# A change to a kernel

A Trainium2 kernel in raw Bass. Each change is traced through the code before it is run; then its result is given, and at the end why.

## The inputs

From the reference program:

~~~python
D_MODEL = 1024
BATCH = 1
SEQ = 1024
DEPTH = 1
DEC_BATCH = 8
DEC_SEQ = 16
PAST_LEN = 512
CHUNK = 64
Q_BLOCK = 128
EPS = 1e-6
NEG = -1e30
A_HEADS = 8
A_HEAD_DIM = 64
A_WIDTH = A_HEADS * A_HEAD_DIM
FOX_FORGET_BIAS = 2.0
B_HEADS = 4
B_QK_DIM = 128
B_V_DIM = 128
B_WIDTH = B_HEADS * B_V_DIM
MLSTM_FORGET_BIAS = 3.0
P_HEADS = 8
P_KEYS = 128
P_EXPERTS = P_KEYS * P_KEYS
P_KEY_DIM = 128
P_HALF = P_KEY_DIM // 2
P_TOPK = 16
P_BLOCK = 256
IN_SIZES = (A_WIDTH, A_WIDTH, A_WIDTH, A_HEADS,
            B_HEADS * B_QK_DIM, B_HEADS * B_QK_DIM, B_WIDTH, B_HEADS, B_HEADS, B_WIDTH,
            D_MODEL, D_MODEL)
IN_WIDTH = 3 * A_WIDTH + A_HEADS + 2 * B_HEADS * B_QK_DIM + 2 * B_WIDTH + 2 * B_HEADS + 2 * D_MODEL
kernel_name = "fox_mlstm_peer_streaming_encoder_step"
~~~

The reference program's inputs, by name, type and shape:

~~~text
x_prompt: float32 [1, 1024, 1024]
x_sample: float32 [8, 16, 1024]
c_prompt: float32 [1, 1024]
c_sample: float32 [8, 1024]
cache_k: float32 [1, 8, 512, 8, 64]
cache_v: float32 [1, 8, 512, 8, 64]
cache_logf: float32 [1, 8, 512, 8]
state_C: float32 [1, 8, 4, 128, 128]
state_n: float32 [1, 8, 4, 128]
state_m: float32 [1, 8, 4]
w_mod: float32 [1, 1024, 6144]
b_mod: float32 [1, 6144]
g_norm1: float32 [1, 1024]
g_norm2: float32 [1, 1024]
w_in: float32 [1, 1024, 5648]
b_in: float32 [1, 5648]
g_qa: float32 [1, 8, 64]
g_ka: float32 [1, 8, 64]
g_hb: float32 [1, 4, 128]
w_pa: float32 [1, 512, 1024]
w_pb: float32 [1, 512, 1024]
w_o: float32 [1, 1024, 1024]
w_pq: float32 [1, 1024, 1024]
sub_keys: float32 [1, 8, 2, 128, 64]
expert_u: float32 [1, 16384, 1024]
expert_v: float32 [1, 16384, 1024]
~~~

## The kernel

This version passes the check below. Parts that the changes do not touch are left out, as marked.

~~~python
from contextlib import ExitStack
import numpy as np
import concourse.bass as bass
from concourse import mybir
from concourse.alu_op_type import AluOpType as ALU
ACT = mybir.ActivationFunctionType
AX = mybir.AxisListType
F32 = mybir.dt.float32
U32 = mybir.dt.uint32
P = 128
D = 1024
KD = D // P
# ... lines 13 to 16 left out
NT = T // P
# ... lines 18 to 20 left out
FIRST = 3
# ... lines 22 to 26 left out
PH, PK, PHALF, TOPK = 8, 128, 64, 16
# ... lines 28 to 31 left out
class Steps:
    def __init__(self, eng, sem, base=0):
        self.eng, self.sem, self.base, self.n = eng, sem, base, 0
# ... lines 35 to 38 left out
    def settle(self):
        self.eng.wait_ge(self.sem, self.base + self.n)
class Mem:
# ... lines 42 to 44 left out
    def clear(self):
        n = 0
        while n < len(self.signals):
# ... lines 48 to 50 left out
            self.nc.gpsimd.sem_clear(range(self.signals[n], self.signals[e] + 1))
            n = e + 1
    def sb(self, name, shape, dt=F32):
        return self.ctx.enter_context(self.nc.sbuf_tensor(name, shape, dt))
    def ps(self, name, shape):
        return self.ctx.enter_context(self.nc.psum_tensor(name, shape, F32))
    def sem(self, name):
        handle = self.ctx.enter_context(self.nc.semaphore(name))
        self.signals.append(handle.num)
        return handle
# ... lines 61 to 77 left out
def phase_modulation(nc, io, modT, A1, A2, ident):
    NG, BPG, RING = 12, 4, 4
    NS = NB + 1
    with ExitStack() as ctx:
# ... lines 82 to 88 left out
        row = m.sb("mod_rows", [P, 2, BPG * P])
# ... lines 90 to 112 left out
        def _(pool):
            pool.memset(row[:, :, :], 0.0).then_inc(rows_zeroed, 1)
        @block.scalar
        def _(act):
# ... lines 117 to 119 left out
            with act.Fori(0, NG // RING) as i:
                for j in range(RING):
# ... lines 122 to 124 left out
                    act.activation(row[0:NS, e, :], ps[0:NS, e, :], ACT.Copy).then_inc(row_ready[e], 1)
        @block.tensor
        def _(pe):
            pe.wait_ge(silu_ready, 1)
            with pe.Fori(0, NG // RING) as i:
                for j in range(RING):
# ... lines 131 to 138 left out
                    for q in range(BPG):
                        mm = pe.transpose(ps_t[:, e, q * P:(q + 1) * P], row[:, e, q * P:(q + 1) * P], ident)
                    mm.then_inc(turned[e], 1)
        @block.vector
        def _(dve):
# ... lines 144 to 146 left out
            with dve.Fori(0, NG // 2) as i:
                for e in range(2):
                    dve.wait_ge(turned[e], i + 2)
                    first = (i * 2 + e) * BPG
                    dve.tensor_tensor(modT[:, bass.ds(first, BPG), :],
                                      ps_t[:, e, :].rearrange("p (q s) -> p q s", s=P)[:, :, 0:NS],
                                      b[:, bass.ds(first, BPG)].unsqueeze(2).to_broadcast([P, BPG, NS]),
# ... lines 154 to 156 left out
            for n, (A, blk) in enumerate(((A1, MOD_SCALE1), (A2, MOD_SCALE2))):
                dve.scalar_tensor_tensor(A[:, :, :], modT[:, blk:blk + KD, :], 1.0,
                                         g12[:, n, :].unsqueeze(2).to_broadcast([P, KD, NS]),
                                         ALU.add, ALU.mult).then_inc(scaled, 1)
            dve.wait_ge(scaled, 2)
def phase_norm(nc, io, tag, src, dst, load, ones, A, modT, shift_blk, chunks=NC):
    prompt = min(chunks * TC, SEQ)
    with ExitStack() as ctx:
# ... lines 165 to 209 left out
        def _(dve):
            for c in range(chunks):
                dve.wait_ge(summed, c + 1)
                dve.tensor_scalar(rs[:, cut[c]], ps[:, c, 0:TC], 1.0 / D, EPS, ALU.mult, ALU.add).then_inc(mean_ready, 1)
            for c in range(chunks):
                dve.wait_ge(root_ready, c + 1)
                dve.reciprocal(rs[:, cut[c]], rs[:, cut[c]]).then_inc(inv_ready, 1)
# ... lines 217 to 219 left out
                dve.tensor_tensor(dst[:, :, cut[c]], src[:, :, cut[c]],
                                  rs[:, cut[c]].unsqueeze(1).to_broadcast([P, KD, TC]), ALU.mult).then_inc(normed, 1)
# ... lines 222 to 224 left out
            for k in range(KD):
                own = dst[:, k, SEQ:T].rearrange("p (b l) -> p b l", l=LS)
                dve.tensor_tensor(own, own, A[:, k, 1:NB + 1].unsqueeze(2).to_broadcast([P, NB, LS]),
                                  ALU.mult).then_inc(sample_scaled, 1)
            for k in range(KD):
                own = dst[:, k, SEQ:T].rearrange("p (b l) -> p b l", l=LS)
                dve.wait_ge(sample_scaled, k + 1)
                dve.tensor_tensor(own, own, modT[:, shift_blk + k, 1:NB + 1].unsqueeze(2).to_broadcast([P, NB, LS]),
                                  ALU.add).then_inc(sample_done, 1)
            dve.wait_ge(sample_done, KD)
def phase_project(nc, io, tag, first_blk, hT, qk, value_rows):
    NR = len(value_rows)
    with ExitStack() as ctx:
# ... lines 238 to 259 left out
        def _(act):
            act.dma_start(bb[:, :], io["b_blk"]).then_inc(b_loaded, 16)
            for r, (n, _) in enumerate(value_rows):
                act.dma_start(br[:, r, :], io["b_row"][n:n + 1, :].to_broadcast([P, 512])).then_inc(b_loaded, 16)
# ... lines 264 to 309 left out
def phase_gates(nc, io, hT, gates, va):
    with ExitStack() as ctx:
# ... lines 312 to 318 left out
        stored = m.sem("new_v_stored")
        block = ctx.enter_context(nc.Block())
        @block.sync
        def _(sp):
            sp.dma_start(bg[:, :], io["b_gate"]).then_inc(loaded, 16)
            sp.dma_start(wg[:, :, :], io["w_gate"]).then_inc(loaded, 16)
            sp.dma_start(io["new_v"], va[:, :, :]).then_inc(stored, 16)
            sp.wait_ge(stored, 16)
# ... lines 327 to 342 left out
def phase_head_norm(nc, io, qk, gqk, pair_ones):
    with ExitStack() as ctx:
# ... lines 345 to 355 left out
        stored = m.sem("new_k_stored")
        block = ctx.enter_context(nc.Block())
        @block.sync
        def _(sp):
# ... lines 360 to 362 left out
            sp.dma_start(io["new_kT"], qk[:, 4:8, :]).then_inc(stored, 16)
            sp.wait_ge(stored, 16)
# ... lines 365 to 403 left out
def phase_forget(nc, io, gates, lf, negF, negFc, negFn):
    with ExitStack() as ctx:
# ... lines 406 to 415 left out
        stored = m.sem("logf_stored")
        block = ctx.enter_context(nc.Block())
        @block.sync
        def _(sp):
            sp.dma_start(clf[:, :], io["cache_logfT"]).then_inc(cache_loaded, 16)
            sp.wait_ge(lf_ready, 1)
            sp.dma_start(io["new_logfT"], lf[0:AH, :]).then_inc(stored, 16)
            sp.wait_ge(stored, 16)
# ... lines 424 to 431 left out
        def _(dve):
# ... lines 433 to 437 left out
            s.settle()
# ... lines 439 to 443 left out
            s.settle()
# ... lines 445 to 448 left out
            s.settle()
def phase_attend_prompt(nc, io, qk, va, negF, haT, ident, causal, head_rows):
    U = 2 * NPT
    BATCH = [(u % NPT) // 4 + 1 for u in range(U)]
    FIRST = [sum(BATCH[:u]) for u in range(U)]
    NBATCH = sum(BATCH)
    with ExitStack() as ctx:
# ... lines 456 to 487 left out
        def _(act):
            with act.Fori(0, 4) as p:
                act.wait_ge(out_ready, p * U + 1)
                act.activation(vp[:, :, :], va[:, 0:NPT, bass.ds(p * P, P)], ACT.Copy).then_inc(staged_v, 1)
                for u in range(U):
# ... lines 493 to 499 left out
                    act.activation(prob[:, u % 2, 0:w], prob[:, u % 2, 0:w], ACT.Copy,
                                   scale=rinv[:, u % 2:u % 2 + 1]).then_inc(prob_ready, 1)
        @block.tensor
        def _(pe):
            with pe.Fori(0, 4) as p:
                def scores(u):
                    hh, t = divmod(u, NPT)
                    if u >= 2:
                        pe.wait_ge(exp_done, p * U + u - 1)
                    rows = slice(hh * AD, (hh + 1) * AD)
                    for lo in range(0, (t + 1) * P, 512):
                        n = min(512, (t + 1) * P - lo)
                        last = lo + n == (t + 1) * P
                        pe.matmul(ps_s[:, u % 2, lo:lo + n], qp[rows, t * P:(t + 1) * P], kp[rows, lo:lo + n],
                                  start=True, stop=False)
                        mm = pe.matmul(ps_s[:, u % 2, lo:lo + n], sel[:, hh, :], negF[:, lo:lo + n],
                                       start=False, stop=not last)
                    mm = pe.matmul(ps_s[:, u % 2, t * P:(t + 1) * P], ident, causal, start=False, stop=True)
                    mm.then_inc(scores_ready, 1)
# ... lines 519 to 521 left out
                scores(0)
                for u in range(U):
                    if u + 1 < U:
                        scores(u + 1)
# ... lines 526 to 546 left out
        def _(dve):
            with dve.Fori(0, 4) as p:
                dve.wait_ge(out_ready, p * U + 1)
                blk = lambda first: qk[:, bass.ds(p + first, 1), 0:SEQ].rearrange("p o t -> p (o t)")
# ... lines 551 to 557 left out
                for u in range(U):
                    hh, t = divmod(u, NPT)
                    dve.wait_ge(exp_done, p * U + u + 1)
                    dve.reciprocal(rinv[:, u % 2:u % 2 + 1], rsum[:, u % 2:u % 2 + 1]).then_inc(rinv_ready, 1)
# ... lines 562 to 573 left out
def phase_attend_streams(nc, io, qk, va, negFc, negFn, haT, spare, ident, stream_rows):
    W = PAST + P
    NP = AH // 2
    with ExitStack() as ctx:
# ... lines 578 to 610 left out
                sp.dma_start(vc[:, j, :, :], io["cache_v"][j]).then_inc(v_loaded[j], 16)
            with sp.Fori(0, NB // 2 - 1) as i:
                for j in range(2):
                    sp.wait_ge(scores_ready, i * 2 + (j + 2))
                    sp.dma_start(kc[:, j, :, :], io["cache_kT"][i * 2 + (j + 2)]).then_inc(k_loaded[j], 16)
                    sp.wait_ge(out_ready, i * 2 + (j + 2))
                    sp.dma_start(vc[:, j, :, :], io["cache_v"][i * 2 + (j + 2)]).then_inc(v_loaded[j], 16)
        @block.gpsimd
        def _(pool):
            pool.memset(qbd[:, :, :], 0.0).then_inc(zeroed, 1)
        @block.scalar
        def _(act):
            with act.Fori(0, NB // 2) as i:
                for j in range(2):
                    act.wait_ge(nmax_ready, i * 2 + (j + 1))
                    act.wait_ge(turned, i * 2 + (j + 1))
                    act.activation(prob[:, j, :], ps_s[:, j, 0:W], ACT.Exp, bias=nmax[:, j:j + 1],
# ... lines 628 to 638 stand in the diff
                pe.matmul(ps_s[:, j, 0:PAST], stream_rows[0:AH, :], negFc[:, bass.ds(b * PAST, PAST)], start=False, stop=True)
                for n in range(NP):
                    pe.matmul(ps_s[:, j, PAST:W], qbd[:, j, n * P:(n + 1) * P], qk[:, 4 + n, SEQ:T], start=(n == 0), stop=False)
                pe.matmul(ps_s[:, j, PAST:W], stream_rows[0:AH, :], negFn[:, :], start=False, stop=False)
                pe.matmul(ps_s[:, j, PAST:W], ident, masks[:, bass.ds(b, 1), :].rearrange("p o t -> p (o t)"),
                          start=False, stop=True).then_inc(scores_ready, 1)
            def values(i, j):
                pe.wait_ge(prob_ready, i * 2 + (j + 1))
                pe.wait_ge(probT_ready, i * 2 + (j + 1))
                for k in range(5):
                    mm = pe.transpose(ps_t[:, k * P:(k + 1) * P], prob[:, j, k * P:(k + 1) * P], ident)
                mm.then_inc(turned, 1)
                pe.wait_ge(v_loaded[j], i * 16 + 16)
                pe.wait_ge(probT_ready, i * 2 + (j + 2))
                pe.wait_ge(out_taken, i * 4 + (2 * j + 1))
                for n in range(NP):
                    for k in range(5):
                        v = vc[:, j, k, n * P:(n + 1) * P] if k < 4 else va[:, NT - 1, n * P:(n + 1) * P]
                        mm = pe.matmul(ps_o[:, n, :], v, probT[:, k, n * 2 * LS:(n + 1) * 2 * LS],
# ... lines 658 to 664 stand in the diff
                scores(i + 1, 0)
                values(i, 1)
            scores(NB // 2 - 1, 1)
            values(NB // 2 - 1, 0)
            values(NB // 2 - 1, 1)
        @block.vector
        def _(dve):
            def place_q(i, j):
                for hh in range(2):
                    rows = slice(hh * AD, (hh + 1) * AD)
                    dve.tensor_scalar(qbd[rows, j, :].rearrange("p (n c) -> p n c", n=NP)[:, :, hh * LS:(hh + 1) * LS],
                                      qk[rows, 0:NP, bass.ds(i * (2 * LS) + (j * LS + SEQ), LS)], AD ** -0.5, None,
                                      ALU.mult).then_inc(q_placed[j], 1)
            def stream(i, j, more):
                dve.wait_ge(scores_ready, i * 2 + (j + 2))
                dve.tensor_reduce(nmax[:, j:j + 1], ps_s[:, j, 0:W], AX.X, ALU.max, negate=True).then_inc(nmax_ready, 1)
                dve.wait_ge(exp_done, i * 2 + (j + 2))
                dve.reciprocal(rinv[:, j:j + 1], rsum[:, j:j + 1]).then_inc(rinv_ready, 1)
# ... lines 683 to 702 left out
def phase_mlstm_rows(nc, io, gates, lf, rows, cols):
    with ExitStack() as ctx:
# ... lines 705 to 719 left out
        stored = m.sem("m_stored")
# ... lines 721 to 724 left out
        def _(sp):
# ... lines 726 to 729 left out
            sp.dma_start(io["new_mT"], m_out[:, :]).then_inc(stored, 16)
            sp.wait_ge(stored, 16)
        @block.vector
        def _(dve):
# ... lines 734 to 738 left out
            s.settle()
            s.did(dve.tensor_tensor_scan(b[:, :], scan_rows[:, 0, :], lf4[:, :], 0.0, ALU.mult, ALU.add))
            s.settle()
            s.did(dve.tensor_tensor(u[:, :], u[:, :], b[:, :], ALU.subtract))
            s.did(dve.tensor_copy(start[:, :], scan_rows[:, 1, :]))
            s.settle()
            s.did(dve.tensor_copy(chunks(start)[:, 1:NPT, 0:1], chunks(b)[:, 0:NPT - 1, P - 1:P]))
            s.did(dve.tensor_copy(d1[:, :], u[:, :]))
            s.settle()
            s.did(dve.tensor_tensor(streams(d1)[:, :, 0:1], streams(u)[:, :, 0:1], m0s[:, :].unsqueeze(2), ALU.max))
            s.settle()
            s.did(dve.tensor_tensor_scan(M[:, :], start[:, :], d1[:, :], 0.0, ALU.add, ALU.max))
            s.settle()
            s.did(dve.scalar_tensor_tensor(neg_m[:, :], b[:, :], -1.0, M[:, :], ALU.mult, ALU.subtract))
            s.did(dve.tensor_scalar(rows[:, 0, :], M[:, :], -1.0, None, ALU.mult))
            s.did(dve.tensor_tensor(chunks(u_end), chunks(u), chunks(M)[:, :, P - 1:P].to_broadcast([BH, NPT, P]), ALU.subtract))
            s.did(dve.tensor_tensor(streams(u_end), streams(u), streams(M)[:, :, LS - 1:LS].to_broadcast([BH, NB, LS]), ALU.subtract))
            s.settle()
# ... lines 757 to 759 left out
            s.settle()
            s.did(dve.tensor_tensor(chunks(rows[:, 1, :]), m0p[:, :].unsqueeze(2).to_broadcast([BH, NPT, P]), chunks(M), ALU.subtract))
            s.did(dve.tensor_tensor(streams(rows[:, 1, :]), m0s[:, :].unsqueeze(2).to_broadcast([BH, NB, LS]), streams(M), ALU.subtract))
            s.settle()
# ... lines 764 to 788 left out
def phase_mlstm(nc, io, qk, kb, vb, rows, cols, hbT, ident, causalT, head_rows):
# ... lines 790 to 792 left out
    with ExitStack() as ctx:
# ... lines 794 to 841 left out
        stored = m.credited("state_stored")
# ... lines 843 to 847 left out
        def _(sp):
# ... lines 849 to 852 left out
            with sp.Fori(0, BH) as h:
                sp.wait_ge(stored, h * 32 + 1)
                sp.dma_start(Cs[:, :, :], io["state_C"][h]).then_inc(cs_loaded, 16)
                sp.wait_ge(state_ready, h * NPT + NPT)
                sp.dma_start(io["new_C_prompt"][h], C[:, :]).then_inc(stored, 16)
                sp.wait_ge(cs_ready, h * NB + NB)
                sp.dma_start(io["new_C_sample"][h], Cs[:, :, :]).then_inc(stored, 16)
            sp.wait_ge(stored, BH * 32 + 1)
# ... lines 861 to 866 left out
        def _(act):
            with act.Fori(0, BH) as h:
                for t in range(NT):
# ... lines 870 to 877 left out
                    if t >= 1:
                        act.wait_ge(num_ready, h * NT + t)
                        act.activation(hb[:, t - 1, :], ps_n[:, (t - 1) % 2, 0:V1], ACT.Copy).then_inc(num_taken, 1)
                act.wait_ge(num_ready, h * NT + NT)
                act.activation(hb[:, NT - 1, :], ps_n[:, (NT - 1) % 2, 0:V1], ACT.Copy).then_inc(num_taken, 1)
# ... lines 883 to 889 left out
        def _(pe):
            pe.wait_ge(consts_loaded, 64)
            with pe.Fori(0, BH) as h:
                def scores(t):
                    tok = slice(t * P, (t + 1) * P)
                    if t >= 2:
                        pe.wait_ge(at_ready, h * NT + t - 1)
                        pe.wait_ge(ws_ready, h * NT + t - 1)
                    pe.matmul(ps_a[:, t % 2, 0:P], sel[:, :], rows[:, 0, tok], start=True, stop=False)
                    pe.matmul(ps_a[:, t % 2, 0:P], ident, causalT if t < NPT else smT[:, :], start=False, stop=True)
                    pe.matmul(ps_a[:, t % 2, P:2 * P], sel[:, :], rows[:, 1, tok], start=True, stop=True)
                    pe.matmul(ps_a[:, t % 2, 2 * P:3 * P], kT[:, tok], q_of(h, tok), start=True, stop=True).then_inc(a_ready, 1)
                pe.wait_ge(staged, h * 3 + 3)
                scores(0)
                for t in range(NT):
                    if t + 1 < NT:
                        scores(t + 1)
# ... lines 907 to 940 left out
        def _(dve):
            dve.wait_ge(consts_loaded, 64)
            with dve.Fori(0, BH) as h:
# ... lines 944 to 946 left out
                dve.wait_ge(stored, h * 32 + 1)
                dve.memset(C[:, :], 0.0).then_inc(staged, 1)
                for t in range(NT):
# ... lines 950 to 954 left out
                    if t == NT - 1:
                        s.n += 1
                        s.settle()
                        dve.tensor_tensor(kwm[:, :, :], kw[:, t % 2, :].unsqueeze(1).to_broadcast([P, NB, P]),
                                          own_rows[:, :].unsqueeze(2).to_broadcast([P, NB, P]), ALU.mult).then_inc(kw_ready, 1)
# ... lines 960 to 964 left out
                    if t == NT - 1:
                        s.n += 1
                        s.settle()
                        dve.tensor_tensor(qm[:, :, :], qa[:, t % 2, :].unsqueeze(1).to_broadcast([P, NB, P]), own[:, :, :],
# ... lines 969 to 983 left out
                s.settle()
                s.did(dve.tensor_tensor(den[:, :], den[:, :], cols[:, 2, :, bass.ds(h, 1)].rearrange("p t o -> p (t o)"), ALU.max))
                s.settle()
                s.did(dve.reciprocal(den[:, :], den[:, :]))
                s.settle()
                assert s.n == DONE
                dve.tensor_tensor(hb[:, :, 0:BD], hb[:, :, 0:BD], den[:, :].unsqueeze(2).to_broadcast([P, NT, BD]),
# ... lines 991 to 996 left out
                dve.tensor_tensor(hb[:, :, 0:BD], hb[:, :, 0:BD], inv[:, :].unsqueeze(2).to_broadcast([P, NT, BD]),
# ... lines 998 to 1137 left out
def phase_turn(nc, x1T, h2T, modT, ident, x1_rows, h2_rows, g2_rows):
    with ExitStack() as ctx:
        m = Mem(nc, ctx)
        gate = m.sb("gate_tiles", [P, 2, KD, P])
        row = m.sb("row_ring", [P, 4, D])
        ps = m.ps("ps_turn", [P, 4, D])
# ... lines 1144 to 1146 left out
        stored = m.sems("row_stored", 4)
# ... lines 1148 to 1153 left out
        for n, (_, to) in enumerate(units):
# ... lines 1155 to 1157 left out
        def _(pool):
            pool.tensor_copy(gate[:, 0], modT[:, MOD_GATE2:MOD_GATE2 + KD, 0:1].to_broadcast([P, KD, P])).then_inc(gate_ready, 1)
            for b in range(NB):
                pool.tensor_copy(gate[:, 1, :, b * LS:(b + 1) * LS],
                                 modT[:, MOD_GATE2:MOD_GATE2 + KD, 1 + b:2 + b].to_broadcast([P, KD, LS])).then_inc(gate_ready, 1)
# ... lines 1163 to 1172 left out
        def take(eng, n, copy):
# ... lines 1174 to 1176 left out
            if n >= 4:
                eng.wait_ge(stored[n % 4], 16 * until[n - 4])
            copy(n).then_inc(row_ready, 1)
        @block.vector
        def _(dve):
            for n in range(0, len(units), 2):
                take(dve, n, lambda n: dve.tensor_copy(row[:, n % 4, :], ps[:, n % 4, :]))
        @block.scalar
        def _(act):
            for n in range(1, len(units), 2):
                take(act, n, lambda n: act.activation(row[:, n % 4, :], ps[:, n % 4, :], ACT.Copy))
        @block.sync
        def _(sp):
            for n, (_, to) in enumerate(units):
                sp.wait_ge(row_ready, n + 1)
                for dst in to:
                    sp.dma_start(dst, row[:, n % 4, :]).then_inc(stored[n % 4], 16)
            for j in range(4):
                sp.wait_ge(stored[j], 16 * stores[j])
def phase_retrieval_scores(nc, io, h2T, score_rows):
    with ExitStack() as ctx:
        m = Mem(nc, ctx)
        w = m.sb("w_pq_ring", [P, 2, KD, P])
        keys = m.sb("sub_keys", [P, PH, PK])
        key = m.sb("head_keys", [P, 2, PK])
        q = m.sb("head_query", [P, 2, TC])
        row = m.sb("score_ring", [P, 2, FIRST, 2 * PK])
# ... lines 1204 to 1212 left out
        stored = m.credited_all("scores_stored", 2)
        block = ctx.enter_context(nc.Block())
        @block.sync
        def _(sp):
            sp.dma_start(keys[:, :, :], io["sub_keysT"]).then_inc(keys_loaded, 16)
            with sp.Fori(0, PH // 2) as i:
# ... lines 1219 to 1222 left out
        def _(pool):
            pool.wait_ge(keys_loaded, 16)
            with pool.Fori(0, PH // 2) as i:
# ... lines 1226 to 1230 left out
        def _(pe):
            with pe.Fori(0, PH // 2) as i:
# ... lines 1233 to 1242 left out
                    for half in range(2):
                        rows = slice(half * PHALF, (half + 1) * PHALF)
                        for t in range(FIRST):
                            mm = pe.matmul(ps_s[:, j, half, t * PK:(t + 1) * PK],
                                           q[rows, j, t * P:(t + 1) * P], key[rows, j, :], start=True, stop=True)
                    mm.then_inc(s_psum[j], 1)
        @block.scalar
        def _(act):
            with act.Fori(0, PH // 2) as i:
                for j in range(2):
                    act.wait_ge(q_psum[j], i + 2)
                    act.wait_ge(s_psum[j], i + 1)
                    act.activation(q[:, j, :], ps_q[:, j, 0:TC], ACT.Copy).then_inc(q_ready[j], 1)
                for j in range(2):
                    act.wait_ge(s_taken[j], i + 2)
                    act.dma_start(score_rows[0:FIRST, bass.ds(i * 2 + j, 1), :, :].rearrange("t o p k -> p t (o k)"),
# ... lines 1259 to 1266 stand in the diff
                for j in range(2):
                    dve.wait_ge(stored[j], i * 16 + 1)
                    dve.wait_ge(s_psum[j], i + 2)
                    dve.tensor_copy(row[:, j, :, :].rearrange("p t (s k) -> p t s k", s=2),
                                    ps_s[:, j, :, 0:FIRST * PK].rearrange("p s (t k) -> p t s k", k=PK)).then_inc(s_taken[j], 1)
            for j in range(2):
                dve.wait_ge(s_taken[j], PH // 2 + 1)
class Rest:
    def __init__(self, nc, io, m, hT, branchT, modT, A2, ident, ones, x1_rows, h2_rows, score_rows):
        self.io, self.hT, self.branchT, self.modT, self.A2, self.ident, self.ones = io, hT, branchT, modT, A2, ident, ones
        self.x1_rows, self.h2_rows, self.score_rows = x1_rows, h2_rows, score_rows
        self.bb = m.sb("b_blocks3", [P, NBLK])
        side = m.sb("rest_scratch", [P, 3328])
        two = lambda a: a.rearrange("p (j t) -> p j t", j=2)
        self.w = side[:, 0:1024].rearrange("p (k c) -> p k c", k=KD)
        self.wp = side[:, 1024:1536].rearrange("p (k c) -> p k c", k=4)
# ... lines 1283 to 1285 left out
        self.row = two(side[:, 1024:3072])
        self.q, self.scores, self.key = side[:, 1024:1792], side[:, 1792:2560], two(side[:, 3072:3328])
# ... lines 1288 to 1340 left out
    def tensor(self, pe):
# ... lines 1342 to 1389 left out
        with pe.Fori(0, PH // 2) as i:
# ... lines 1391 to 1407 left out
    def scalar_start(self, act, t):
        if t == 0:
            act.wait_ge(self.loaded, 16)
        if t == 2:
# ... lines 1412 to 1424 left out
            for n in range(self.UNITS):
# ... lines 1426 to 1428 left out
                act.activation(self.row[:, n % 2, :].rearrange("p (b c) -> p b c", b=2),
                               self.ps[:, 4 + 2 * (n % 2):6 + 2 * (n % 2), :], ACT.Copy).then_inc(self.row_ready, 1)
                act.wait_ge(self.row_ready, n + 1)
                rows = (self.x1_rows, self.h2_rows)[n // self.TILES][FIRST + n % self.TILES]
                act.dma_start(rows, self.row[:, n % 2, :]).then_inc(self.rows_stored[n % 2], 16)
            for j in range(2):
                act.wait_ge(self.rows_stored[j], self.UNITS // 2 * 16)
    def scalar_step(self, act, t, i, j):
# ... lines 1437 to 1442 left out
        if t == 2:
            act.wait_ge(self.q_psum[j], i + 2)
            act.wait_ge(self.s_psum, i * 2 + (j + 1))
            act.activation(self.q.rearrange("p (c t) -> p c t", c=2), self.chunks(0, 0), ACT.Copy).then_inc(self.q_ready, 1)
            act.wait_ge(self.s_psum, i * 2 + (j + 2))
            HT = self.TILES // 2
            for e in range(2):
                act.wait_ge(self.scores_stored, i * 64 + (32 * j + 16 * e + 1))
                for half in range(2):
                    banks = self.ps[:, 4 + 2 * half:6 + 2 * half, :].rearrange("p b c -> p (b c)")
                    act.activation(self.scores.rearrange("p (t s k) -> p t s k", s=2, k=PK)[:, :, half, :],
                                   banks[:, e * HT * PK:(e + 1) * HT * PK].rearrange("p (t k) -> p t k", k=PK),
                                   ACT.Copy).then_inc(self.s_taken, 1)
                act.wait_ge(self.s_taken, i * 8 + (4 * j + 2 * e + 3))
                act.dma_start(self.score_rows[FIRST + e * HT:FIRST + (e + 1) * HT, bass.ds(i * 2 + j, 1), :, :]
                              .rearrange("t o p k -> p t (o k)"),
                              self.scores.rearrange("p (t k) -> p t k", k=2 * PK)).then_inc(self.scores_stored, 16)
    def vector_start(self, dve, t):
# ... lines 1461 to 1465 left out
        dve.tensor_scalar(self.rs.rearrange("p (c t) -> p c t", c=2), self.chunks(0, 0), 1.0 / D, EPS,
                          ALU.mult, ALU.add).then_inc(self.mean_ready, 1)
        dve.wait_ge(self.root_ready, 1)
        dve.reciprocal(self.rs, self.rs).then_inc(self.inv_ready, 1)
        dve.wait_ge(self.inv_ready, 1)
        dve.tensor_tensor(self.hT[:, :, self.COLS], self.branchT[:, :, self.COLS],
                          self.rs.unsqueeze(1).to_broadcast([P, KD, T - TC]), ALU.mult).then_inc(self.normed, 1)
        dve.wait_ge(self.normed, 1)
        for A, op, done in ((self.A2[:, :, 1:NB + 1], ALU.mult, self.scaled),
                            (self.modT[:, MOD_SHIFT2:MOD_SHIFT2 + KD, 1:NB + 1], ALU.add, self.shifted)):
            for k in range(KD):
                if done is self.shifted:
                    dve.wait_ge(self.scaled, k + 1)
                own = self.hT[:, k, SEQ:T].rearrange("p (b l) -> p b l", l=LS)
                dve.tensor_tensor(own, own, A[:, k, :].unsqueeze(2).to_broadcast([P, NB, LS]), op).then_inc(done, 1)
    def vector_step(self, dve, t, i, j):
# ... lines 1482 to 1493 left out
        if t == 1:
# ... lines 1495 to 1502 left out
            dve.tensor_tensor(streams(self.tmp[:, j, :]), streams(self.ps[:, 2 * j + 1, SEQ - 2 * TC:TC]),
                              gate(1, NB + 1).unsqueeze(2).to_broadcast([P, NB, LS]), ALU.mult).then_inc(self.o_scaled[j], 1)
            dve.wait_ge(self.o_scaled[j], i + 1)
            dve.tensor_tensor(x1(SEQ, T), self.tmp[:, j, :], self.xb[:, j, SEQ - TC:T - TC], ALU.add).then_inc(self.o_taken[j], 1)
def phase_experts(nc, io, hT, branchT, modT, A2, ident, ones, score_rows, x1_rows, h2_rows, g2_rows):
    K = TOPK
    HALF = K // 2
    N1 = FIRST * PH
    def u_slot(first, n, k):
        if first:
            return k % HALF, n * 2 + k // HALF
        slot = (k + HALF) % K
        return slot, (n + N1 if slot < HALF else n - N1)
    with ExitStack() as ctx:
        m = Mem(nc, ctx)
        u = m.sb("u_rows", [P, HALF, D])
        v = m.sb("v_rows", [P, K, D])
        h2 = m.sb("h2_rows_sb", [P, D])
        g2 = m.sb("g2_rows_sb", [P, D])
        acc = m.sb("acc", [P, 2, D])
        more_u = hT.rearrange("p k t -> p (k t)")[:, 0:HALF * D].rearrange("p (s d) -> p s d", s=HALF)
        u_at = lambda slot: u[:, slot, :] if slot < HALF else more_u[:, slot - HALF, :]
# ... lines 1525 to 1530 stand in the diff
        cand = m.sb("cand", [P, K, K])
        fv = m.sb("best", [P, 2, K])
        fi = m.sb("best_at", [P, K], U32)
        ab = m.sb("best_pair", [P, 2, K], U32)
        hot = m.sb("hot", [P, 2, K, K])
        pick = m.sb("picked_f", [P, 2, K])
        pick_u = m.sb("picked", [P, 2, 2, K], U32)
        eidx = m.sb("expert_index", [P, 2, K], U32)
        neg = m.sb("neg_best", [P, 2])
        g = m.sb("gates16", [P, 2, K])
        gsum = m.sb("gates_sum", [P, 2])
        ginv = m.sb("gates_inv", [P, 2])
        dot = m.sb("dots", [P, 2, K])
        actv = m.sb("gelu", [P, 2, K])
# ... lines 1545 to 1550 stand in the diff
        chosen = m.sem("chosen")
# ... lines 1552 to 1557 stand in the diff
        dots_ready = u_used[HALF - 1]
        dots_of = lambda first, units: (units * 2 if first else units + N1) + 1
        gelu_ready = m.sem("gelu_ready")
        wgt_ready = m.sem("wgt_ready")
        acc_zeroed = m.sem("acc_zeroed")
        h2_loaded = m.sem("h2_loaded")
        g2_loaded = m.sem("g2_loaded")
        joined = m.sem("joined")
        combined = m.credited("combined")
        stored = m.credited("y_stored")
        rest = Rest(nc, io, m, hT, branchT, modT, A2, ident, ones, x1_rows, h2_rows, score_rows)
        block = ctx.enter_context(nc.Block())
        nothing = lambda *_: None
        def over_units(eng, per_unit, tile_start=nothing, tile_end=nothing, rest_start=nothing, rest_step=nothing):
            for t in range(FIRST):
                tile_start(t, True)
                rest_start(eng, t)
                with eng.Fori(0, PH // 2) as i:
                    for j in range(2):
                        per_unit(True, t, i * 2 + (t * PH + j), j)
                        rest_step(eng, t, i, j)
                tile_end(t, True)
            with eng.Fori(0, NT - FIRST) as r:
                tile_start(r + FIRST, False)
                with eng.Fori(0, PH // 2) as i:
                    for j in range(2):
                        per_unit(False, r + FIRST, r * PH + i * 2 + (FIRST * PH + j), j)
                tile_end(r + FIRST, False)
        @block.tensor
        def _(pe):
            rest.tensor(pe)
        flat = score_rows.rearrange("t h p k -> (t h) p k")
        @block.sync
# ... lines 1591 to 1604 stand in the diff
                if t is FIRST - 1:
                    for j in range(2):
                        sp.wait_ge(rest.rows_stored[j], rest.UNITS // 2 * 16)
                    sp.wait_ge(rest.scores_stored, PH * 32 + 1)
                sp.wait_ge(combined, t + 2)
                sp.dma_start(h2[:, :], h2_rows[t + 1]).then_inc(h2_loaded, 16)
                sp.dma_start(io["y"][t], acc[:, 0, :]).then_inc(stored, 16)
# ... lines 1612 to 1625 stand in the diff
                    pool.tensor_tensor(eidx[:, j, cut], pick_u[:, j, 0, cut], pick_u[:, j, 1, cut], ALU.add).then_inc(idx_ready, 1)
                pool.wait_ge(tables_ready, 1)
                pool.wait_ge(idx_ready, n * 2 + 2)
                def gather(rows, table, k, loaded):
# ... lines 1630 to 1639 stand in the diff
                        pool.wait_ge(tables_ready, 1)
                        pool.wait_ge(v_used[k + 3], n + 1)
                    gather(v[:, k, :], "expert_v", k, v_loaded[k])
            over_units(pool, unit)
        @block.scalar
        def _(act):
            def weigh(n, j):
# ... lines 1647 to 1662 stand in the diff
                step(dve.tensor_copy(sif[:, :, :], sc[:, j, :, 0:K]))
                for half in range(2):
                    a = sc[:, j, half, :]
                    step(dve.max(sv[:, half, 0:8], a))
                    s.did(dve.max_index(si[:, half, 0:8], sv[:, half, 0:8], a))
                    step(dve.match_replace(a, sv[:, half, 0:8], a, -3e38))
                    step(dve.max(sv[:, half, 8:16], a))
                    step(dve.max_index(si[:, half, 8:16], sv[:, half, 8:16], a))
                s.did(dve.tensor_scalar(sif[:, 0, :], si[:, 0, :], float(PK), None, ALU.mult))
                step(dve.tensor_copy(sif[:, 1, :], si[:, 1, :]))
                dve.tensor_tensor(cand[:, :, :], sv[:, 0, :].unsqueeze(2).to_broadcast([P, K, K]),
                                  sv[:, 1, :].unsqueeze(1).to_broadcast([P, K, K]), ALU.add).then_inc(sc_used, 1)
                dve.wait_ge(sc_used, n + 2)
                step(dve.tensor_copy(neg[:, j:j + 1], cand[:, 0, 0:1]))
                c = cand[:, :, :].rearrange("p a b -> p (a b)")
                step(dve.max(fv[:, j, 0:8], c))
                s.did(dve.max_index(fi[:, 0:8], fv[:, j, 0:8], c))
                step(dve.match_replace(c, fv[:, j, 0:8], c, -3e38))
                step(dve.max(fv[:, j, 8:16], c))
                s.did(dve.max_index(fi[:, 8:16], fv[:, j, 8:16], c))
                dve.tensor_scalar(neg[:, j:j + 1], fv[:, j, 0:1], -1.0, None, ALU.mult).then_inc(best_ready, 1)
                s.settle()
                s.did(dve.tensor_scalar(ab[:, 0, :], fi[:, :], 4, None, ALU.logical_shift_right))
                step(dve.tensor_scalar(ab[:, 1, :], fi[:, :], 15, None, ALU.bitwise_and))
                for half in range(2):
                    s.did(dve.tensor_tensor(hot[:, half], ab[:, half, :].unsqueeze(2).to_broadcast([P, K, K]),
                                            iota[:, :].unsqueeze(1).to_broadcast([P, K, K]), ALU.is_equal))
                s.settle()
                for half in range(2):
                    s.did(dve.tensor_tensor(hot[:, half], hot[:, half],
                                            sif[:, half, :].unsqueeze(1).to_broadcast([P, K, K]), ALU.mult))
                s.settle()
# ... lines 1695 to 1715 stand in the diff
                dve.wait_ge(wgt_ready, n + 1)
                dve.wait_ge(acc_zeroed, t + 1)
                for k in range(K):
                    dve.wait_ge(v_loaded[k], n * 16 + 16)
                    if k >= 2:
                        dve.wait_ge(v_used[k - 2], n + 2)
                    dve.scalar_tensor_tensor(acc[:, k % 2, :], v[:, k, :], wgt[:, j, k:k + 1], acc[:, k % 2, :],
                                             ALU.mult, ALU.add).then_inc(v_used[k], 1)
                for k in (K - 2, K - 1):
                    dve.wait_ge(v_used[k], n + 2)
            def tile_end(t, first):
                dve.tensor_tensor(acc[:, 0, :], acc[:, 0, :], acc[:, 1, :], ALU.add).then_inc(joined, 1)
                dve.wait_ge(g2_loaded, t * 16 + 16)
                dve.wait_ge(joined, t * 2 + 1)
                dve.tensor_tensor(acc[:, 0, :], acc[:, 0, :], g2[:, :], ALU.mult).then_inc(joined, 1)
                dve.wait_ge(joined, t * 2 + 2)
# ... lines 1732 to 1739 stand in the diff
    x1_rows = scratch("x1_rows", (NT, P, D))
    h2_rows = scratch("h2_rows", (NT + 1, P, D))
    g2_rows = scratch("g2_rows", (NT, P, D))
    score_rows = scratch("score_rows", (NT + 1, PH, P, 2 * PK))
    with ExitStack() as whole:
        g = Mem(nc, whole)
        consts = g.sb("consts", [P, 2 * P])
        ident, ones = consts[:, 0:P], consts[:, P:2 * P]
        modT = g.sb("modT", [P, 6 * KD, NB + 1])
        A1 = g.sb("A1", [P, KD, NB + 1])
        A2 = g.sb("A2", [P, KD, NB + 1])
        phase_constants(nc, io["consts"][:, 0:2 * P], "constants", consts)
        phase_modulation(nc, io, modT, A1, A2, ident)
        if upto < 2:
            return
        hT = g.sb("hT", [P, KD, T])
# ... lines 1756 to 1793 left out
        first = ExitStack()
        mT = Mem(nc, first).sb("mergedT", [P, KD, TC])
        phase_merge(nc, io, hT, haT, hbT, mT)
        phase_out(nc, io, mT, modT, branchT)
        first.close()
        phase_norm(nc, io, "2", branchT, hT, False, ones, A2, modT, MOD_SHIFT2, 1)
        phase_turn(nc, branchT, hT, modT, ident, x1_rows, h2_rows, g2_rows)
        phase_retrieval_scores(nc, io, hT, score_rows)
        phase_experts(nc, io, hT, branchT, modT, A2, ident, ones, score_rows, x1_rows, h2_rows, g2_rows)
_DEV = 99
_OUTS = [("new_v", (P, NT, AH * AD)), ("new_kT", (P, 4, T)), ("new_logfT", (AH, T)),
         ("new_mT", (BH, NB + 1)), ("new_C_prompt", (BH, P, BD + 1)), ("new_C_sample", (BH, P, NB, BD + 1)),
         ("y", (NT, P, D))]
def kernel(**a):
# ... lines 1808 to 1818 left out
    x = np.concatenate([f["x_prompt"].reshape(SEQ, D), f["x_sample"].reshape(NB * LS, D)])
# ... lines 1820 to 1823 left out
    w_gate, b_gate = np.zeros((D, GATE_W), np.float32), np.zeros((GATE_W, 1), np.float32)
    for row, i in ((GATE_F, 3), (GATE_I, 7), (GATE_LF, 8)):
        w_gate[:, row:row + int(off[i + 1] - off[i])] = w_in[:, cut(i)]
        b_gate[row:row + int(off[i + 1] - off[i]), 0] = b_in[cut(i)]
# ... lines 1828 to 1838 left out
    arrays = {
# ... lines 1840 to 1849 left out
        "w_pqT": cols(f["w_pq"][0], PH).reshape(PH, P, KD, P),
        "sub_keysT": f["sub_keys"][0].transpose(1, 3, 0, 2).reshape(P, PH, PK),
# ... lines 1852 to 1883 left out
    y = got["y"].reshape(T, D)
# ... lines 1885 to 1891 left out
    return (np.ascontiguousarray(y[None, 0:SEQ]), np.ascontiguousarray(y[SEQ:T].reshape(NB, LS, D)),
            prompt(k), prompt(v), prompt(lf), whole(st[None, :, :, 0:BD]), whole(st[None, :, :, BD]), whole(mm[:, 0][None]),
            sample(k), sample(v), sample(lf), whole(ss[..., 0:BD]), whole(ss[..., BD]), whole(mm[:, 1:].T))
~~~

## The check

Each version is built for the chip and then run in the instruction-level simulator with its race detector on. The run must end, and the outputs must be finite and agree with the reference within bounds. A version can fail by a data race, a semaphore race, a deadlock, NaN or inf, wrong values, a read of memory that it has not written, or a refusal by the build. The simulator fills memory that was never written with NaN and refuses most reads of bytes that still belong to an earlier tile.

## Change 1, to the kernel above

~~~diff
--- before.py
+++ after.py
@@ -628,11 +628,11 @@
                                    accum_out=rsum[:, j:j + 1]).then_inc(exp_done, 1)
         @block.tensor
         def _(pe):
-            def scores(i, j):
+            def scores(i, j, slot_new=False):
                 b = i * 2 + j
                 pe.wait_ge(k_loaded[j], i * 16 + 16)
                 pe.wait_ge(q_placed[j], i * 2 + 2)
-                if i is not 0:
+                if not slot_new:
                     pe.wait_ge(exp_done, i * 2 + j)
                 for n in range(NP):
                     pe.matmul(ps_s[:, j, 0:PAST], qbd[:, j, n * P:(n + 1) * P], kc[:, j, n, :], start=(n == 0), stop=False)
@@ -658,7 +658,7 @@
                                        start=(k == 0), stop=(k == 4))
                 mm.then_inc(out_ready, 1)
             pe.wait_ge(masks_loaded, 16)
-            scores(0, 0)
+            scores(0, 0, True)
             with pe.Fori(0, NB // 2 - 1) as i:
                 scores(i, 1)
                 values(i, 0)
@@ -1259,8 +1259,9 @@
                                   row[:, j, :, :]).then_inc(stored[j], 16)
             for j in range(2):
                 act.wait_ge(stored[j], 16 * PH // 2 + 1)
-            act.dma_start(score_rows[NT, 0], row[:, 0, 0, :]).then_inc(stored[0], 16)
-            act.wait_ge(stored[0], 16 * PH // 2 + 16 + 1)
+            for h in range(2):
+                act.dma_start(score_rows[NT, h], row[:, 0, 0, :]).then_inc(stored[0], 16)
+            act.wait_ge(stored[0], 16 * PH // 2 + 32 + 1)
         @block.vector
         def _(dve):
             with dve.Fori(0, PH // 2) as i:
@@ -1525,6 +1526,7 @@
         sc = m.sb("scores", [P, 2, 2, PK])
         iota = m.sb("iota16", [P, K])
         token = m.sb("token", [1, 1])
+        zero = m.sb("zero", [P, 1])
         sv = m.sb("half_best", [P, 2, K])
         si = m.sb("half_index", [P, 2, K], U32)
         sif = m.sb("half_index_f", [P, 2, K])
@@ -1545,6 +1547,7 @@
         wgt = m.sb("weights", [P, 2, K])
         iota_loaded = m.sem("iota_loaded")
         tables_ready = m.sem("tables_ready")
+        zero_set = m.sem("zero_set")
         sc_loaded = m.sem("sc_loaded")
         u_loaded, v_loaded = m.sems("u_loaded", K), m.sems("v_loaded", K)
         u_used, v_used = m.credited_all("u_used", K), m.credited_all("v_used", K)
@@ -1552,6 +1555,7 @@
         sc_used = m.credited("sc_used")
         best_ready = m.sem("best_ready")
         exp_ready = m.sem("exp_ready")
+        ginv_ready = m.sem("ginv_ready")
         g_ready = m.sem("g_ready")
         pick_ready = m.sem("pick_ready")
         idx_ready = m.sem("idx_ready")
@@ -1591,14 +1595,17 @@
         def _(sp):
             sp.dma_start(iota[:, :], io["iota16"]).then_inc(iota_loaded, 16)
             sp.dma_start(h2[:, :], h2_rows[0]).then_inc(h2_loaded, 16)
-            sp.dma_start(sc[:, 0, :, :], flat[0].rearrange("p (s k) -> p s k", s=2)).then_inc(sc_loaded, 16)
+            for n in range(2):
+                if n:
+                    sp.wait_ge(sc_loaded, 16)
+                sp.dma_start(sc[:, n, :, :], flat[n].rearrange("p (s k) -> p s k", s=2)).then_inc(sc_loaded, 16)
             def tile_start(t, first):
                 sp.wait_ge(combined, t + 1)
                 sp.dma_start(g2[:, :], g2_rows[t]).then_inc(g2_loaded, 16)
             def unit(first, t, n, j):
-                sp.wait_ge(sc_used, n + 1)
-                sp.wait_ge(sc_loaded, n * 16 + 16)
-                sp.dma_start(sc[:, 1 - j, :, :], flat[n + 1].rearrange("p (s k) -> p s k", s=2)).then_inc(sc_loaded, 16)
+                sp.wait_ge(sc_used, n + 2)
+                sp.wait_ge(sc_loaded, n * 16 + 32)
+                sp.dma_start(sc[:, j, :, :], flat[n + 2].rearrange("p (s k) -> p s k", s=2)).then_inc(sc_loaded, 16)
             def tile_end(t, first):
                 sp.wait_ge(dots_ready, dots_of(first, t * PH + PH))
                 sp.dma_start(h2[:, :], x1_rows[t]).then_inc(h2_loaded, 16)
@@ -1612,14 +1619,16 @@
             over_units(sp, unit, tile_start, tile_end, rest.sync_start, rest.sync_step)
             sp.wait_ge(stored, NT * 16 + 1)
             sp.wait_ge(h2_loaded, NT * 32 + 16)
+            sp.wait_ge(sc_loaded, NT * PH * 16 + 32)
         @block.gpsimd
         def _(pool):
             pool.memset(token[:, :], 0.0).then_inc(tables_ready, 1)
             def unit(first, t, n, j):
                 if not first:
                     pool.wait_ge(rest.s_psum, PH + 1)
-                pool.wait_ge(v_used[0], n + 1)
-                pool.wait_ge(dots_ready, dots_of(first, n))
+                    pool.wait_ge(u_used[HALF], n - (N1 - 1))
+                pool.wait_ge(best_ready, n + 1)
+                pool.wait_ge(u_used[0], dots_of(first, n))
                 pool.wait_ge(pick_ready, n * 2 + 2)
                 for e in range(2):
                     cut = slice(e * HALF, (e + 1) * HALF)
@@ -1630,10 +1639,10 @@
                     pool.indirect_dma_start(rows, None, io[table],
                                             bass.IndirectOffsetOnAxis(ap=eidx[:, j, k:k + 1], axis=0)).then_inc(loaded, 16)
                 for k in range(K):
-                    slot, _ = u_slot(first, n, k)
-                    if first and k >= HALF and k % 2 == 0:
+                    slot, before = u_slot(first, n, k)
+                    if k % 2 == 0:
                         pool.wait_ge(tables_ready, 1)
-                        pool.wait_ge(u_used[slot + 1], n * 2 + 2)
+                        pool.wait_ge(u_used[slot + 1], before + 1)
                     gather(u_at(slot), "expert_u", k, u_loaded[slot])
                 for k in range(K):
                     if k % 4 == 0:
@@ -1647,16 +1656,21 @@
                 act.wait_ge(best_ready, n + 1)
                 act.activation(g[:, j, :], fv[:, j, :], ACT.Exp, bias=neg[:, j:j + 1],
                                accum_out=gsum[:, j:j + 1]).then_inc(exp_ready, 1)
+            def tile_start(t, first):
+                act.wait_ge(combined, t + 1)
+                act.wait_ge(stored, t * 16 + 1)
+                act.activation(acc[:, :, :].rearrange("p a d -> p (a d)"), zero[:, :].to_broadcast([P, 2 * D]),
+                               ACT.Copy).then_inc(acc_zeroed, 1)
             def unit(first, t, n, j):
+                weigh(n + 1, 1 - j)
                 act.wait_ge(dots_ready, dots_of(first, n + 1))
                 act.activation(actv[:, j, :], dot[:, j, :], ACT.Gelu).then_inc(gelu_ready, 1)
-                weigh(n + 1, 1 - j)
+            act.wait_ge(zero_set, 1)
             weigh(0, 0)
-            over_units(act, unit, nothing, nothing, rest.scalar_start, rest.scalar_step)
+            over_units(act, unit, tile_start, nothing, rest.scalar_start, rest.scalar_step)
         @block.vector
         def _(dve):
             def choose(n, j):
-                dve.sem_clear(chosen)
                 s = Steps(dve, chosen)
                 step = lambda ins: (s.did(ins), s.settle())
                 dve.wait_ge(sc_loaded, n * 16 + 16)
@@ -1695,21 +1709,22 @@
                 step(dve.tensor_reduce(pick[:, :, :], hot[:, :, :, :], AX.X, ALU.add))
                 for half in range(2):
                     dve.tensor_copy(pick_u[:, j, half, :], pick[:, half, :]).then_inc(pick_ready, 1)
+                s.settle()
+            def normalise(n, j):
                 dve.wait_ge(exp_ready, n + 1)
-                step(dve.reciprocal(ginv[:, j:j + 1], gsum[:, j:j + 1]))
+                dve.reciprocal(ginv[:, j:j + 1], gsum[:, j:j + 1]).then_inc(ginv_ready, 1)
+                dve.wait_ge(ginv_ready, n + 1)
                 dve.tensor_scalar(g[:, j, :], g[:, j, :], ginv[:, j:j + 1], None, ALU.mult).then_inc(g_ready, 1)
-            def tile_start(t, first):
+            def unit(first, t, n, j):
+                choose(n + 1, 1 - j)
                 dve.wait_ge(h2_loaded, t * 32 + 16)
-                dve.wait_ge(combined, t + 1)
-                dve.wait_ge(stored, t * 16 + 1)
-                dve.memset(acc[:, :, :], 0.0).then_inc(acc_zeroed, 1)
-            def unit(first, t, n, j):
                 for k in range(K):
                     slot, before = u_slot(first, n, k)
                     dve.wait_ge(u_loaded[slot], before * 16 + 16)
                     dve.tensor_tensor_reduce(u_at(slot), u_at(slot), h2[:, :], 1.0, 0.0, ALU.mult, ALU.add,
                                              dot[:, j, k:k + 1]).then_inc(u_used[slot], 1)
-                choose(n + 1, 1 - j)
+                dve.sem_clear(chosen)
+                normalise(n + 1, 1 - j)
                 dve.wait_ge(gelu_ready, n + 1)
                 dve.wait_ge(g_ready, n + 1)
                 dve.tensor_tensor(wgt[:, j, :], actv[:, j, :], g[:, j, :], ALU.mult).then_inc(wgt_ready, 1)
@@ -1732,8 +1747,11 @@
                 dve.wait_ge(h2_loaded, t * 32 + 32)
                 dve.tensor_tensor(acc[:, 0, :], acc[:, 0, :], h2[:, :], ALU.add).then_inc(combined, 1)
             dve.wait_ge(iota_loaded, 16)
+            dve.memset(zero[:, :], 0.0).then_inc(zero_set, 1)
             choose(0, 0)
-            over_units(dve, unit, tile_start, tile_end, rest.vector_start, rest.vector_step)
+            dve.sem_clear(chosen)
+            normalise(0, 0)
+            over_units(dve, unit, nothing, tile_end, rest.vector_start, rest.vector_step)
             dve.wait_ge(combined, NT + 1)
 def build(nc, io, upto=99):
     scratch = lambda name, shape: nc.dram_tensor(name, shape, F32).ap()
~~~

### Trace

1. The diff, hunk by hunk.
 - `scores` in streams: `if i is not 0` becomes a `slot_new` flag, touching the `exp_done` wait.
 - Retrieval: two stores, to `score_rows[NT, 0]` and `[NT, 1]`, and a final wait of 64+32+1 on `stored[0]`.
 - Experts: new `zero` [P,1], and new semaphores `zero_set` and `ginv_ready`.
 - Sync: `sc` is preloaded twice, then `flat[n + 2]` goes into slot j; a closing wait is added.
 - Pool: `v_used[0]` and `dots_ready` waits go; `best_ready`, `u_used[0]` and `u_used[HALF]` come in; the slot wait covers all even k.
 - Act: it zeroes `acc` in `tile_start`, and `weigh(n+1)` precedes Gelu(n).
 - Vector: `choose(n+1)` precedes the dots, `normalise` is split off, the clear of `chosen` moves, and `tile_start` disappears.

2. Streams. The loop `scores(i, 1)` and the tail `scores(NB // 2 - 1, 1)` waited before and still wait. Only `scores(0, 0, True)` skips. `scores(i + 1, 0)` passes no flag and waits. The behaviour is identical.

3. Tail rows. `score_rows` is (NT+1, PH, P, 256), so [NT, 1] exists and `row[:, 0, 0, :]` is [P,256]. `stored[0]` carries a credit of 1, four loop stores (64) and two more (32), total 97. The wait of 97 is the full sum, so it cannot pass early. T is 1152 and NT is 9, hence 72 units. The largest index is 71+2=73, which is `score_rows[9, 1]`, now written.

4. `sc` ring. Load 0 goes to slot 0; sync waits for 16; load 1 goes to slot 1. Unit 0 waits `sc_used` >= 2 (credit plus choose(0)) and `sc_loaded` >= 32, then loads row 2 into slot 0. Every read of `sc` in choose(0) is settled before the `cand` instruction that increments `sc_used`. Unit 8 waits for 10 and 160, then loads row 10 into slot 0. Unit 71 loads row 73 into slot 1. The end total is 74*16 = 1184 = 72*16+32. One load is in flight at a time, so `choose(n)` waiting for n*16+16 cannot be met by mixed partial counts, a danger the Trainium skill's DMA page describes for two transfers sharing a semaphore.

5. Does the deeper prefetch read rows that `Rest` has not stored? Row 24 (tile 3, head 0) is now loaded in sync unit 22, before `tile_end`. Its two stores are issued in act's step for n=16. Act's step 17 waits `scores_stored` >= 33, both landed. Gelu(20) follows on act, vector unit 20 waits for it, then runs choose(22) in unit 21; sync unit 22 waits `sc_used` >= 24, which is choose(22). Row 25 (head 1) is loaded in unit 23. Act step 18 waits >= 65; choose(23) follows Gelu(21). Row 26 comes after `scores_stored` >= 257 in `tile_end`. All three have a chain.

6. `chosen`. Choose(0) starts at zero, ends with `s.settle()`, and only then comes `dve.sem_clear(chosen)`. In a unit, choose(n+1) settles, the dots run on other semaphores, and the clear follows. No increment is outstanding at the clear. `normalise` uses `ginv_ready`: the wait n+1 directly follows increment n+1, so `ginv` is visible before it is read as a scalar.

7. Double buffers under the earlier choose. Choose(n+2) writes `fv`, `neg` and `pick_u` in slot n%2. weigh(n) read `fv` and `neg`; normalise(n) waited `exp_ready`. Pool read `pick_u` for unit n; its gathers followed `idx_ready`, and vector unit n waited `v_loaded`, so that read is over. `pick` is single: its two copies read it, then the next choose reduces into it without a wait on the copies. This is write-after-read on the same strict FIFO engine, with many settled instructions between. weigh(n+1) overwrites `g` and `gsum` of n-1; wgt(n-1) was waited through `wgt_ready`, and the reciprocal through `ginv_ready`, before choose(n+1) raised `best_ready`.

8. Pool and `eidx`. Is slot j still read by gathers of n-2 once `v_used[0]` goes? `u_used[0]` >= 2n+1 means dot k=8 of unit n-1 finished. Before it, vector had waited every `u_loaded` and `v_loaded` of n-2, so those gathers have landed. In the later loop n+25 = 1+48+(n-24), again unit n-1. At n=24 it is 49, reached in unit 23.

9. U slots. First loop, n=3, k=0: slot 0, wait `u_used[1]` >= 7, that is credit plus six uses. k=8: >= 8, needing this unit's k=1 dot. Later loop, n=24, k=0: slot 8, `u_used[9]` >= 1, and the hT region is guarded by `rest.s_psum` >= 9; k=8: slot 0, `u_used[1]` >= 49 = 1+48. n=71, k=0 needs 48 = 1+47. The skill's PSUM page gives VectorE as strict FIFO, so slot+1 being done covers slot. V groups wait `v_used[k + 3]` >= n+1, exactly the earlier n uses.

10. `acc`. Act waits `combined` >= t+1 and `stored` >= t*16+1, then writes all 2048 floats from `zero`, which vector set before `zero_set`. Vector waits `acc_zeroed` >= t+1 before the first accumulation. The y store and both join reads are past. A step-0 fp32 SBUF read is legal for ScalarE. The `h2` wait t*32+16 precedes every dot, and the +32 load is issued only after the tile's dots.

11. Cycles? Vector unit n: choose(n+1) needs load n+1, issued in sync unit n-1, which needs choose(n-1). normalise(n+1) needs weigh(n+1), which act issues before Gelu(n), needing only `best_ready`. Pool unit n needs choose(n) and the dots of n-1. At a tile edge act waits for vector's `tile_end`, which needs sync loads, Pool's gathers and earlier act work. Sync unit m now follows vector's rest step m-2; the rest waits are partly left out, but a need for sync's step m there would reach two steps ahead. No printed cycle.

12. Space. Large: u 32768, v 65536, h2+g2 8192, acc 8192, hT and branchT 73728, scratch 13312, consts 1024, modT 1728, A1+A2 576, sc 2048, cand 1024, hot 2048: 210176. The small ones before the change add 1820, giving 211996 of about 212800. `b_blocks3` needs 144 bytes, and `zero` 4, or 32 if padded. It fits on printed lines; other persistent tensors are left out. Two more semaphores look harmless.

13. Forecast: no fault emerges. The riskiest new access is the early read of score rows 24 and 25, closed by act's `scores_stored` waits carried through `gelu_ready` and `sc_used`. What remains is tight space and the hidden rest waits. A pass is expected.

Verdict before the run: it passes the check (chance of passing: 84 in 100).

### Result

The version passed the check.

## Why change 1 passed

A near version failed with a semaphore race:

~~~text
SemaphoreRace: DVE (I-7068) waits for semaphore $133 sc_loaded >= 16, which can be met by SP (I-5212) (incremented it to 16) and also by SP (I-5213) (incremented it to 32): on hardware the wait may pass after either.
~~~

From that version to this one:

~~~diff
--- before.py
+++ after.py
@@ -1597,4 +1597,6 @@
             sp.dma_start(h2[:, :], h2_rows[0]).then_inc(h2_loaded, 16)
             for n in range(2):
+                if n:
+                    sp.wait_ge(sc_loaded, 16)
                 sp.dma_start(sc[:, n, :, :], flat[n].rearrange("p (s k) -> p s k", s=2)).then_inc(sc_loaded, 16)
             def tile_start(t, first):
@@ -1670,5 +1672,4 @@
         def _(dve):
             def choose(n, j):
-                dve.sem_clear(chosen)
                 s = Steps(dve, chosen)
                 step = lambda ins: (s.did(ins), s.settle())
@@ -1723,4 +1724,5 @@
                     dve.tensor_tensor_reduce(u_at(slot), u_at(slot), h2[:, :], 1.0, 0.0, ALU.mult, ALU.add,
                                              dot[:, j, k:k + 1]).then_inc(u_used[slot], 1)
+                dve.sem_clear(chosen)
                 normalise(n + 1, 1 - j)
                 dve.wait_ge(gelu_ready, n + 1)
@@ -1748,4 +1750,5 @@
             dve.memset(zero[:, :], 0.0).then_inc(zero_set, 1)
             choose(0, 0)
+            dve.sem_clear(chosen)
             normalise(0, 0)
             over_units(dve, unit, nothing, tile_end, rest.vector_start, rest.vector_step)
~~~

The weak place is the double preload of `sc`. Both DMAs increment `sc_loaded` by 16, and `choose(0, 0)` waits for `sc_loaded` >= 16 before it reads `sc[:, 0]`. In the near version both were issued with nothing between them. The message says exactly that: the DVE wait for 16 can be met by SP (I-5212), to 16, and also by SP (I-5213), to 32.

The Trainium skill's DMA page gives the rule. Each DMA's increments come from engines that finish independently, so two DMAs in flight on one semaphore can fill a count before the first has landed.

Here `if n: sp.wait_ge(sc_loaded, 16)` holds the second load until the first has its full 16. Only the first load can then bring the count to 16. The other lines of that diff move `dve.sem_clear(chosen)` and touch neither `sc_loaded` nor its waits. The steady loop keeps the same property: unit n waits for `n * 16 + 32`, the total of all n+2 earlier loads, before issuing row n+2. The last unit, 71, waits for 1168 and issues row 73, and the closing wait asks for 9*8*16+32 = 1184 = 74*16.

Slot reuse is closed separately by `sp.wait_ge(sc_used, n + 2)`. The credit plus `choose(n)` reaches it, after that choose's settled reads of slot j.

The trace in hindsight. The forecast was right. Step 4 decided it: it ran "load 0 goes to slot 0; sync waits for 16; load 1 goes to slot 1" and named the shared-semaphore danger that the near version met. Step 5's "its two stores" is loose: both stores are of head 0, and row 24, tile `FIRST`, lies in the `e = 0` store alone, so waiting for both is more than enough. Recounted: 64+32+1 = 97, 72 units, 1184, row 24 stored in step 16 and loaded in unit 22, 48 = 1+47 at n=71, and 210176+1820 = 211996 of about 212800 bytes. Step 10's "legal for ScalarE" for a step-0 read is accepted by the build and run, while the chip is not run. Steps 5, 11 and 12 leaned in part on left-out `Rest` lines or unseen tensors. The pass settles their doubts about a cycle and about space for this build.

To carry over. When a prefetch is deepened so that several DMAs count on one semaphore, check for each wait on it that a DMA which the wait does not count is issued only after that wait or after the full count of those it counts, the preloads ahead of the loop included, or that each slot has its own semaphore.
